# A change to a kernel

A Trainium2 kernel in Tile. Each change is traced through the code before it is run; then its result is given, and at the end why.

## The inputs

From the reference program:

~~~python
D_MODEL = 1024
BATCH = 1
SEQ = 256
DEPTH = 1
CONV_CH = 512
CONV_KERNEL = 31
ATTN_HEADS = 4
ATTN_HEAD_DIM = 64
ATTN_V_DIM = 2 * ATTN_HEAD_DIM
ATTN_WIDTH = ATTN_HEADS * ATTN_V_DIM
MIX_WIDTH = CONV_CH + ATTN_WIDTH
IN_COLS = 2 * CONV_CH + 3 * ATTN_WIDTH
N_EXPERTS = 32
TOP_K = 4
D_FF = D_MODEL
SWIGLU_LIMIT = 7.0
SWIGLU_ALPHA = 1.702
Q_BLOCK = 128
ROW_BLOCK = 256
N_MOD = 6
EPS = 1e-5
kernel_name = "hymba_conformer_diffattn_moe_adaln"
_drawn_inputs = setup_inputs
def setup_inputs(seed: int = 0) -> dict:
    key = jax.random.key(seed)
    ks = jax.random.split(key, 24)
    L, D, E = DEPTH, D_MODEL, N_EXPERTS
    n = lambda k, shape, s: jax.random.normal(k, shape, jnp.float32) * s
    return {
        "x": n(ks[0], (BATCH, SEQ, D), 1.0),
        "c": n(ks[1], (BATCH, D), 1.0),
        "w_ada": n(ks[2], (L, D, N_MOD * D), 0.5 * D ** -0.5),
        "b_ada": n(ks[3], (L, N_MOD * D), 0.02),
        "norm1_g": 1.0 + n(ks[4], (L, D), 0.02),
        "w_in": n(ks[5], (L, D, IN_COLS), D ** -0.5),
        "q_norm_g": 1.0 + n(ks[6], (L, ATTN_HEAD_DIM), 0.02),
        "k_norm_g": 1.0 + n(ks[7], (L, ATTN_HEAD_DIM), 0.02),
        "lambda_q1": n(ks[8], (L, ATTN_HEAD_DIM), 0.1),
        "lambda_k1": n(ks[9], (L, ATTN_HEAD_DIM), 0.1),
        "lambda_q2": n(ks[10], (L, ATTN_HEAD_DIM), 0.1),
        "lambda_k2": n(ks[11], (L, ATTN_HEAD_DIM), 0.1),
        "subln_g": 1.0 + n(ks[12], (L, ATTN_V_DIM), 0.02),
        "conv_w": n(ks[13], (L, CONV_KERNEL, CONV_CH), CONV_KERNEL ** -0.5),
        "conv_b": n(ks[14], (L, CONV_CH), 0.02),
        "conv_ln_g": 1.0 + n(ks[15], (L, CONV_CH), 0.02),
        "conv_ln_b": n(ks[16], (L, CONV_CH), 0.02),
        "w_out": n(ks[17], (L, MIX_WIDTH, D), MIX_WIDTH ** -0.5),
        "norm2_g": 1.0 + n(ks[18], (L, D), 0.02),
        "w_router": n(ks[19], (L, D, E), D ** -0.5),
        "b_router": n(ks[20], (L, E), 0.01),
        "w_gate_up": n(ks[21], (L, E, D, 2 * D_FF), D ** -0.5),
        "b_gate_up": n(ks[22], (L, E, 2 * D_FF), 0.02),
        "w_down": n(ks[23], (L, E, D_FF, D), D_FF ** -0.5),
        "b_down": n(jax.random.fold_in(key, 99), (L, E, D), 0.02),
    }
def setup_inputs(seed=0):
    import zlib
    import numpy as np
    out = dict(_drawn_inputs(seed))
    spreads = {}
    factors = {'norm1_g': 6.111,
     'q_norm_g': 8.0,
     'k_norm_g': 8.0,
     'lambda_q1': 3.524,
     'lambda_k1': 8.0,
     'lambda_q2': 8.0,
     'subln_g': 7.83,
     'conv_b': 8.0,
     'conv_ln_g': 8.0,
     'conv_ln_b': 8.0,
     'norm2_g': 3.878,
     'b_router': 4.593,
     'b_gate_up': 8.0,
     'b_down': 8.0}
    for name, (base, spread) in spreads.items():
        noise = np.random.default_rng([zlib.crc32(name.encode()), seed]).standard_normal(out[name].shape)
        drawn = base * np.exp(spread * noise) if base else spread * noise
        out[name] = __import__('jax').numpy.asarray(drawn.astype(out[name].dtype))
    for name, factor in factors.items():
        out[name] = (out[name] * factor).astype(out[name].dtype)
    return out
~~~

## The kernel

This version passes the check below.

~~~python
import concourse.bass as bass
import concourse.tile as tile
from concourse import mybir
F32 = mybir.dt.float32
BF = mybir.dt.bfloat16
I32 = mybir.dt.int32
AF = mybir.ActivationFunctionType
OP = mybir.AluOpType
AX = mybir.AxisListType
ET = mybir.EngineType
PSUM = bass.MemoryType.PSUM
T = 256
NT = 2
KD = 8
NE = 32
EPS = 1e-5
LAM0 = 0.2
SLOPES = [2.0 ** (-2 * (h + 1)) for h in range(4)]
PC = {}
_n = 0
for _name, _w in (("c", 8), ("n1", 8), ("n2", 8), ("bada", 48), ("cw", 124), ("cb", 4), ("lg", 4), ("lb", 4),
                  ("qg", 1), ("kg", 1), ("sg", 1), ("lam", 256), ("br", 32), ("wr", 256)):
    PC[_name] = (_n, _n + _w)
    _n += _w
NPAR = _n
def hybrid_layer(tc, xT_d, par_d, ada_d, win_d, wout_d, bgu_d, bdn_d, wgu_d, wdn_d, out_d):
    nc = tc.nc
    V, A, G, TE = nc.vector, nc.scalar, nc.gpsimd, nc.tensor
    opened = []
    def pool(**kw):
        p = tc.tile_pool(reuse_waits="tile", **kw)
        r = p.__enter__()
        opened.append((r, p))
        return r
    def close(r):
        i = [j for j, (a, _) in enumerate(opened) if a is r][0]
        opened.pop(i)[1].__exit__(None, None, None)
    cp = pool(name="keep", bufs=1, side="left")
    ringA = pool(name="ringA", bufs=8, side="left")
    ringW = pool(name="ringW", bufs=4, side="left")
    mid = pool(name="mid", bufs=1, side="left")
    early = pool(name="early", bufs=1, side="right")
    par = mid.tile([128, NPAR], F32, name="par")
    nc.sync.dma_start(par, par_d)
    xT = cp.tile([128, KD, T], F32, name="xT")
    for i in range(2):
        nc.sync.dma_start(xT[:, 4 * i:4 * i + 4], xT_d[:, 4 * i:4 * i + 4])
    def pc(name, i=None, j=None):
        a, b = PC[name]
        if i is None:
            return par[:, a:b]
        return par[:, a + i:a + (i + 1 if j is None else j)]
    def chunk(src, pl=ringA):
        t = pl.tile([128, 2048], F32, name="w")
        nc.sync.dma_start(t, src)
        return t
    ADA, WI, WO = {}, {}, {}
    def load_ada(s, q):
        ADA[s, q] = chunk(ada_d[s, q])
    pad = early.tile([128, 4, T + 31], F32, name="pad")
    acc = early.tile([128, 4, T], F32, name="acc")
    mean512 = early.tile([128, 128], F32, name="mean512")
    lp = early.tile([128, 2, 64], F32, name="lp")
    sq1 = early.tile([128, KD, T], F32, name="hT")
    qT = early.tile([128, 4, T], F32, name="qT")
    kT = early.tile([128, 4, T], F32, name="kT")
    alibi = early.tile([128, 4, NT, T], BF, name="alibi")
    bgu = early.tile([NE, 2048], F32, name="s8")
    vt = early.tile([128, NT, 512], F32, name="vt")
    b3m = early.tile([NE, 2048], BF, name="osb")
    dist = early.tile([128, NT, T], F32, name="sqq")
    for q in range(4):
        load_ada(1, q)
        load_ada(0, q)
        WI[0, q] = chunk(win_d[q])
    for c in range(2):
        WI[1, c] = chunk(win_d[4 + c])
    load_ada(4, 0)
    load_ada(4, 1)
    nc.sync.dma_start(bgu, bgu_d)
    for c in range(2):
        WI[2, c] = chunk(win_d[6 + c])
    load_ada(4, 2)
    load_ada(4, 3)
    for c in range(2):
        WI[3, c] = chunk(win_d[8 + c])
    fold_w = [ringW.tile([128, 2048], F32, name="w") for i in range(2)]
    for s in (3, 2):
        for q in range(4):
            load_ada(s, q)
    WO[0] = [chunk(wout_d[0, c], ringW) for c in range(2)]
    dgrid = mid.tile([128, 128], I32, name="dgrid")
    G.iota(dgrid, pattern=[[1, 128]], base=0, channel_multiplier=-1)
    iota = cp.tile([128, T], F32, name="iota")
    G.iota(iota, pattern=[[1, T]], base=1, channel_multiplier=0, allow_small_or_imprecise_dtypes=True)
    G.iota(dist, pattern=[[-128, NT], [1, T]], base=0, channel_multiplier=-1,
           allow_small_or_imprecise_dtypes=True)
    def rms_scale(ss, n, width, tag, between=lambda: None):
        m, r, t, u = [(cp if tag == "2" and i == 1 else mid).tile([128, width], I32 if i == 2 else F32, name=x + tag)
                      for i, x in enumerate(("rm", "rr", "rsi", "rsu"))]
        V.tensor_scalar(m, ss, 1.0 / n, EPS, op0=OP.mult, op1=OP.add)
        between()
        V.tensor_scalar(t, m.bitcast(I32), -0.5, 1597463007.0, op0=OP.mult, op1=OP.add)
        y = t.bitcast(F32)
        for i in range(3):
            V.tensor_tensor(u, y, y, OP.mult)
            between()
            V.scalar_tensor_tensor(u, u, -0.5, m, op0=OP.mult, op1=OP.mult)
            between()
            V.scalar_tensor_tensor(r if i == 2 else y, u, 1.5, y, op0=OP.add, op1=OP.mult)
            between()
        return r
    order = tc.manual_schedule(engines={ET.PE, ET.DVE, ET.Activation, ET.SP, ET.Pool})
    order.__enter__()
    zero = mid.tile([128, 512], BF, name="zero")
    V.memset(zero, 0.0)
    identf = cp.tile([128, 128], F32, name="identf")
    V.tensor_scalar(identf, dgrid, 0.0, None, op0=OP.is_equal)
    V.memset(mean512, 1.0 / 512)
    V.memset(pad[:, :, 0:15], 0.0)
    V.memset(pad[:, :, 15 + T:], 0.0)
    fold = mid.tile([128, 32], F32, name="fold")
    V.tensor_add(fold, identf[:, 0:32], identf[:, 32:64])
    V.tensor_add(fold, fold, identf[:, 64:96])
    V.tensor_add(fold, fold, identf[:, 96:128])
    cwp = mid.tile([128, 4, 32], F32, name="cwp")
    V.memset(cwp[:, :, 31:], 0.0)
    quad = mid.tile([128, 1], F32, name="quad")
    V.memset(quad, 0.0)
    for i in range(4):
        V.memset(quad[32 * i:32 * i + 1], 1.0)
    ps_c = pool(name="ps_c", bufs=1, space=PSUM, side="right")
    pcr = [ps_c.tile([128, 512], F32, name=f"cr{i}") for i in range(2)]
    for i in range(8):
        TE.matmul(pcr[i % 2], zero[:, 0:128], zero, start=True, stop=True)
    cs = mid.tile([128, KD], F32, name="cs")
    A.activation(cs, pc("c"), AF.Sigmoid)
    V.tensor_mul(cs, cs, pc("c"))
    V.tensor_copy(cwp[:, :, 0:31], pc("cw").rearrange("p (j i) -> p j i", i=31))
    crow = cp.tile([128, 1024], F32, name="crow")
    for h in range(2):
        for k in range(4):
            TE.transpose(pcr[h][:, k * 128:k * 128 + 128], cs[:, 4 * h + k:4 * h + k + 1].to_broadcast([128, 128]),
                         identf)
    for h in range(2):
        A.activation(crow[:, 512 * h:512 * h + 512], pcr[h], AF.Copy)
    modT = cp.tile([128, 6, KD], F32, name="modT")
    pcw = ps_c.tile([128, 4, 32], F32, name="ss")
    cwq = cwp.rearrange("p j (g s) -> p (j g) s", s=4)
    for b in range(4):
        for i in range(4):
            TE.matmul(pcw[32 * i:32 * i + 32, b], identf[:, 32 * b:32 * b + 32], cwq[:, :, i], start=True, stop=True)
    cwr = mid.tile([128, 4, 4, 8], F32, name="cwr")
    A.activation(cwr.rearrange("p b j g -> p b (j g)"), pcw, AF.Copy)
    def make_folds(i):
        V.tensor_tensor(fold_w[i].rearrange("p (n b c) -> p n b c", b=4, c=32),
                        fold[:, None, None, :].to_broadcast([128, 16, 4, 32]),
                        cwr[:, :, 2 * i:2 * i + 2].rearrange("p b j g -> p (j g) b")[:, :, :, None]
                        .to_broadcast([128, 16, 4, 32]), OP.mult)
    make_folds(1)
    def mod(s, q, halves=(0, 1)):
        for i in halves:
            w = ADA[s, q][:, i * 1024:i * 1024 + 1024]
            V.scalar_tensor_tensor(w, w, 1.0, crow, op0=OP.mult, op1=OP.mult,
                                   accum_out=modT[:, s, 2 * q + i:2 * q + i + 1])
        if 1 not in halves:
            return
        m = modT[:, s, 2 * q:2 * q + 2]
        V.tensor_add(m, m, pc("bada", 8 * s + 2 * q, 8 * s + 2 * q + 2))
    for q in range(4):
        part = slice(2 * q, 2 * q + 2)
        A.activation(sq1[:, part], xT[:, part], AF.Square)
    ssr = ps_c.tile([128, T], F32, name="ss")
    for k in range(KD):
        g = k % 4 * 32
        TE.matmul(ssr[g:g + 32], mean512[:, 0:32], sq1[:, k], start=k < 4, stop=k > 3)
    ssrow = mid.tile([128, T], F32, name="ssrow")
    A.activation(ssrow, ssr, AF.Copy)
    ss1 = ps_c.tile([128, NT], F32, name="ss")
    for t in range(NT):
        TE.matmul(ss1[:, t:t + 1], ssrow[:, t * 128:t * 128 + 128], quad, start=True, stop=True)
    a1 = mid.tile([128, KD], F32, name="a1")
    def scale1(q):
        ks = slice(2 * q, 2 * q + 2)
        V.scalar_tensor_tensor(a1[:, ks], modT[:, 1, ks], 1.0, pc("n1", 2 * q, 2 * q + 2), op0=OP.add, op1=OP.mult)
    r1 = rms_scale(ss1, 2, NT, "1")
    mod(1, 0)
    scale1(0)
    mod(0, 0)
    rb = ps_c.tile([128, T], F32, name="rb")
    for t in range(NT):
        TE.transpose(rb[:, t * 128:t * 128 + 128], r1[:, t:t + 1].to_broadcast([128, 128]), identf)
    hT = early.tile([128, KD, T], F32, name="hT")
    def norm_x(q):
        ks = slice(2 * q, 2 * q + 2)
        V.tensor_mul(hT[:, ks], xT[:, ks], rb[:, None, :].to_broadcast([128, 2, T]))
    def make_h(q):
        for k in range(2 * q, 2 * q + 2):
            if k % 2:
                A.activation(hT[:, k], hT[:, k], AF.Identity, scale=a1[:, k:k + 1], bias=modT[:, 0, k:k + 1])
            else:
                V.tensor_scalar(hT[:, k], hT[:, k], a1[:, k:k + 1], modT[:, 0, k:k + 1],
                                op0=OP.mult, op1=OP.add)
    pcv = [ps_c.tile([128, 2, T], F32, name=f"cv{j}") for j in range(4)]
    def conv_in(q, j):
        for g in range(2):
            for kk in range(2):
                k = 2 * q + kk
                o = kk * 1024 + g * 512 + j * 128
                TE.matmul(pcv[j][:, g], WI[0, q][:, o:o + 128], hT[:, k], start=k == 0 and g == 0,
                          stop=k == KD - 1, skip_group_check=True)
    JS = (2, 3, 1, 0)
    XS = {}
    def spread(j):
        XS[j] = early.tile([128, 4, T + 28], F32, name="xs", bufs=2)
        for b in range(4):
            px = ps_s.tile([128, T + 28], F32, name="pt", bufs=2)
            for i in range(4):
                TE.matmul(px[32 * i:32 * i + 32], identf[:, 32 * b:32 * b + 32],
                          pad[:, j, i:i + T + 28], start=True, stop=True)
            A.activation(XS[j][:, b], px, AF.Copy)
    def conv(j):
        pcn = ps_s.tile([128, T], F32, name="pc")
        for g in range(8):
            for b in range(4):
                o = (j % 2 * 8 + g) * 128 + b * 32
                TE.matmul(pcn[32 * b:32 * b + 32], fold_w[j // 2][:, o:o + 32], XS[j][:, b, 4 * g:4 * g + T],
                          start=g == 0, stop=g == 7)
        A.activation(acc[:, j], pcn, AF.Identity, bias=pc("cb", j))
    tiny = mid.tile([128, 1], F32, name="tiny")
    def table(f):
        A.activation(tiny, identf[:, 0:1], f)
    b3 = cp.tile([96, 2048], BF, name="b3")
    identb = mid.tile([128, 128], BF, name="identb")
    before = mid.tile([128, 128], BF, name="before")
    onesb = mid.tile([128, 128], BF, name="onesb")
    ehot = cp.tile([96, NE], BF, name="ehot")
    eh = early.tile([96, 3, NE], F32, name="eh")
    lam = mid.tile([128, 2], F32, name="lam")
    gq8 = mid.tile([128, 1], F32, name="gq8")
    sg8 = mid.tile([128, 1], F32, name="sg8")
    for q in range(4):
        if q:
            mod(1, q)
            scale1(q)
            mod(0, q)
        norm_x(q)
        make_h(q)
        if q == 0:
            A.activation(dist, dist, AF.Abs)
        elif q == 1:
            for h in range(2):
                A.activation(alibi[:, h], dist, AF.Copy, scale=-SLOPES[h])
        elif q == 2:
            for h in range(2, 4):
                A.activation(alibi[:, h], dist, AF.Copy, scale=-SLOPES[h])
        else:
            table(AF.Sigmoid)
        for j in JS:
            conv_in(q, j)
            if q == 3:
                sg = early.tile([128, T], F32, name="qn", bufs=2)
                A.activation(sg, pcv[j][:, 1], AF.Sigmoid)
                V.tensor_mul(pad[:, j, 15:15 + T], pcv[j][:, 0], sg)
                if j == JS[1]:
                    make_folds(0)
    close(ps_c)
    ps_s = pool(name="ps_s", bufs=1, space=PSUM, side="right")
    mixT = mid.tile([128, KD, T], F32, name="mixT")
    pall = early.tile([128, 8, T], F32, name="s8")
    osb = early.tile([128, 8, 128], F32, name="osb")
    PQ, SQ = {}, {}
    def proj(w, t):
        PQ[w, t] = ps_s.tile([128, 512], F32, name="pq", bufs=4)
        for k in range(KD):
            TE.matmul(PQ[w, t], hT[:, k, t * 128:t * 128 + 128],
                      WI[1 + w, k // 4][:, (k % 4) * 512:(k % 4) * 512 + 512], start=k == 0, stop=k == KD - 1)
    def head_squares(w, t):
        if t == 0:
            SQ[w] = mid.tile([128, NT, 8], F32, name=f"sq{w}")
        sq = early.tile([128, 512], F32, name="sqq")
        A.activation(sq, PQ[w, t], AF.Square)
        V.tensor_reduce(SQ[w][:, t], sq.rearrange("p (g i) -> p g i", i=64), axis=AX.X, op=OP.add)
    def head_norm(w):
        r = rms_scale(SQ[w].rearrange("p a b -> p (a b)"), 64, 16, f"q{w}")
        for t in range(NT):
            qn = early.tile([128, 8, 64], F32, name="qn", bufs=2)
            V.tensor_mul(qn, PQ[w, t].rearrange("p (g i) -> p g i", i=64),
                         r[:, 8 * t:8 * t + 8, None].to_broadcast([128, 8, 64]))
            PQ[w, t] = qn
    def head_turn(w, t):
        qn = PQ[w, t]
        tp = ps_s.tile([128, 4, 128], F32, name="pt", bufs=2)
        for h in range(4):
            TE.transpose(tp[:, h], qn[:, 2 * h:2 * h + 2].rearrange("p a b -> p (a b)"), identf)
        ts = slice(t * 128, t * 128 + 128)
        A.activation((qT, kT)[w][:, :, ts], tp, AF.Copy, scale=(gq8, pc("kg"))[w])
    SC, SM = {}, {}
    def scores(h):
        SC[h] = sp = [ps_s.tile([128, NT, T], F32, name="pq", bufs=4) for c in range(2)]
        for t in range(NT):
            for c in range(2):
                cs_ = slice(64 * c, 64 * c + 64)
                TE.matmul(sp[c][:, t], qT[cs_, h, t * 128:t * 128 + 128], kT[cs_, h], start=t == 0, stop=False,
                          skip_group_check=True)
        for c in range(2):
            TE.matmul(sp[c], identb, alibi[:, h], start=False, stop=True, skip_group_check=True)
    def softmax(h):
        sp = SC.pop(h)
        nm = early.tile([128, 2, NT], F32, name="nm", bufs=2)
        for c in range(2):
            V.tensor_reduce(nm[:, c], sp[c], axis=AX.X, op=OP.max, negate=True)
        p1 = early.tile([128, NT, T], F32, name="p1", bufs=2)
        sm = early.tile([128, 2, NT], F32, name="smx", bufs=2)
        for c in range(2):
            for t in range(NT):
                A.activation(p1[:, t] if c else pall[:, 2 * h + t], sp[c][:, t], AF.Exp, bias=nm[:, c, t:t + 1],
                             accum_out=sm[:, c, t:t + 1])
        SM[h] = p1, sm
    def difference(h):
        p1, sm = SM.pop(h)
        V.reciprocal(sm, sm)
        V.tensor_mul(sm[:, 1], sm[:, 1], nlam.to_broadcast([128, NT]))
        for t in range(NT):
            p0 = pall[:, 2 * h + t]
            V.tensor_scalar(p0, p0, sm[:, 0, t:t + 1], None, op0=OP.mult)
            V.scalar_tensor_tensor(p0, p1[:, t], sm[:, 1, t:t + 1], p0, op0=OP.mult, op1=OP.add)
    PO = {}
    def turn_p(h):
        for u in (2 * h, 2 * h + 1):
            pt = ps_s.tile([128, NT, 128], F32, name="pt", bufs=2)
            for kt in range(NT):
                TE.transpose(pt[:, kt], pall[:, u, kt * 128:kt * 128 + 128], identf)
            A.activation(pall[:, u], pt.rearrange("p a b -> p (a b)"), AF.Copy)
    def attend(u):
        h = u // 2
        if u % 4 == 0:
            PO[u // 4] = ps_s.tile([128, 4, 128], F32, name="po")
        po = PO[u // 4][:, u % 4]
        for kt in range(NT):
            TE.matmul(po, pall[:, u, kt * 128:kt * 128 + 128], vt[:, kt, h * 128:h * 128 + 128], start=kt == 0, stop=kt == NT - 1)
    def head_out(i, **kw):
        sq = early.tile([128, 4, 128], F32, name="sqq")
        A.activation(sq, PO[i], AF.Square)
        ss = mid.tile([128, 4], F32, name="sso", bufs=2)
        V.tensor_reduce(ss, sq, axis=AX.X, op=OP.add)
        ro = rms_scale(ss, 128, 4, f"o{i}", **kw)
        V.tensor_mul(osb[:, 4 * i:4 * i + 4], PO[i], ro[:, :, None].to_broadcast([128, 4, 128]))
    def head_mix(h):
        pt = ps_s.tile([128, NT, 128], F32, name="pt", bufs=2)
        for t in range(NT):
            TE.transpose(pt[:, t], osb[:, 2 * h + t], identf)
        A.activation(mixT[:, 4 + h], pt.rearrange("p a b -> p (a b)"), AF.Copy, scale=sg8)
    proj(0, 0)
    spread(2)
    head_squares(0, 0)
    mod(4, 0)
    V.tensor_scalar(identb, dgrid, 0.0, None, op0=OP.is_equal)
    V.tensor_scalar(before, dgrid, 0.0, None, op0=OP.is_gt)
    V.memset(onesb, 1.0)
    V.tensor_scalar(gq8, pc("qg"), 0.125, None, op0=OP.mult)
    V.tensor_scalar(sg8, pc("sg"), 1.0 - LAM0, None, op0=OP.mult)
    proj(0, 1)
    conv(2)
    spread(3)
    A.activation(b3[0:32], bgu, AF.Copy)
    mod(4, 1)
    head_squares(0, 1)
    head_norm(0)
    proj(1, 0)
    conv(3)
    spread(1)
    V.tensor_sub(bgu, bgu, b3[0:32])
    A.activation(b3m, bgu, AF.Copy)
    for t in range(NT):
        head_turn(0, t)
    mod(4, 2)
    head_squares(1, 0)
    V.tensor_sub(bgu, bgu, b3m)
    A.activation(b3[32:64], b3m, AF.Copy)
    A.activation(b3[64:96], bgu, AF.Copy)
    proj(1, 1)
    spread(0)
    mod(4, 3)
    for i in range(2):
        V.tensor_mul(lp[:, i], pc("lam", 128 * i, 128 * i + 64), pc("lam", 128 * i + 64, 128 * i + 128))
    V.tensor_reduce(lam, lp, axis=AX.X, op=OP.add)
    head_squares(1, 1)
    head_norm(1)
    A.activation(lam, lam, AF.Exp)
    nlam = mid.tile([128, 1], F32, name="nlam")
    V.tensor_sub(nlam, lam[:, 1:2], lam[:, 0:1])
    V.tensor_scalar(nlam, nlam, -LAM0, None, op0=OP.add)
    proj(2, 0)
    for t in range(NT):
        head_turn(1, t)
    scores(0)
    A.activation(vt[:, 0], PQ[2, 0], AF.Copy)
    mod(3, 0)
    proj(2, 1)
    softmax(0)
    A.activation(vt[:, 1], PQ[2, 1], AF.Copy)
    scores(1)
    mod(3, 1, (0,))
    difference(0)
    conv(1)
    softmax(1)
    turn_p(0)
    scores(2)
    mod(3, 1, (1,))
    difference(1)
    conv(0)
    WO[1] = [chunk(wout_d[1, c], ringW) for c in range(2)]
    for q in range(4):
        load_ada(5, q)
    mu = ps_s.tile([128, T], F32, name="pc")
    for j in JS:
        TE.matmul(mu, mean512, acc[:, j], start=j == JS[0], stop=j == JS[-1])
    softmax(2)
    turn_p(1)
    for u in range(4):
        attend(u)
    scores(3)
    V.tensor_sub(acc, acc, mu[:, None, :].to_broadcast([128, 4, T]))
    sqc = early.tile([128, 4, T + 31], F32, name="pad")
    A.activation(sqc[:, :, :T], acc, AF.Square)
    difference(2)
    softmax(3)
    vsr = ps_s.tile([128, T], F32, name="pc")
    for j in range(4):
        TE.matmul(vsr[32 * j:32 * j + 32], mean512[:, 0:32], sqc[:, j, :T], start=True, stop=True)
    vrow = mid.tile([128, T], F32, name="ssrow")
    A.activation(vrow, vsr, AF.Copy)
    vs = ps_s.tile([128, 2], F32, name="pc")
    for t in range(NT):
        TE.matmul(vs[:, t:t + 1], vrow[:, t * 128:t * 128 + 128], quad, start=True, stop=True)
    turn_p(2)
    rv = rms_scale(vs, 1, NT, "c")
    rbc = ps_s.tile([128, T], F32, name="pc")
    for t in range(NT):
        TE.transpose(rbc[:, t * 128:t * 128 + 128], rv[:, t:t + 1].to_broadcast([128, 128]), identf)
    difference(3)
    table(AF.Sigmoid)
    for j in range(4):
        V.tensor_mul(acc[:, j], acc[:, j], rbc)
        A.activation(sqc[:, j, :T], acc[:, j], AF.Sigmoid, scale=pc("lg", j), bias=pc("lb", j))
        V.tensor_scalar(acc[:, j], acc[:, j], pc("lg", j), pc("lb", j), op0=OP.mult, op1=OP.add)
    for j in range(4):
        V.tensor_mul(mixT[:, j], acc[:, j], sqc[:, j, :T])
    head_out(0)
    turn_p(3)
    for u in range(4, 8):
        attend(u)
    po4 = [ps_s.tile([128, 2, T], F32, name="pq", bufs=4) for i in range(4)]
    def out_proj(d, i, ks, first=False, last=False):
        for k in ks:
            o = (k % 2) * 1024 + d * 128
            TE.matmul(po4[d // 2][:, d % 2], WO[i][k // 2][:, o:o + 128], mixT[:, 4 * i + k],
                      start=first and k == 0 and d % 2 == 0, stop=last and k == 3, skip_group_check=True)
    a2 = cp.tile([128, KD], F32, name="a2")
    for d in range(2):
        out_proj(d, 0, range(4), True)
    head_out(1)
    for h in range(2):
        head_mix(h)
    mod(3, 2)
    for d in range(2, 6):
        out_proj(d, 0, range(4), True)
    V.scalar_tensor_tensor(a2, modT[:, 4], 1.0, pc("n2"), op0=OP.add, op1=OP.mult)
    wr = mid.tile([128, KD, NE], F32, name="wr")
    V.tensor_mul(wr, pc("wr").rearrange("p (k e) -> p k e", e=NE), a2[:, :, None].to_broadcast([128, KD, NE]))
    mod(3, 3)
    for h in (2, 3):
        head_mix(h)
    for d in (6, 7):
        out_proj(d, 0, range(4), True)
    sh2 = modT[:, 3]
    rbias = mid.tile([128, NE], F32, name="rbias")
    sb = ps_s.tile([128, NE], F32, name="pc")
    for k in range(KD):
        TE.matmul(sb, sh2[:, k:k + 1].to_broadcast([128, 128]), pc("wr", 32 * k, 32 * k + 32),
                  start=k == 0, stop=k == KD - 1)
    mod(2, 0)
    mod(2, 1)
    V.tensor_add(rbias, sb, pc("br"))
    for i in range(3):
        V.tensor_scalar(eh[:, i], dgrid[:96, :NE], -32.0 * i, None, op0=OP.is_equal)
    V.tensor_add(eh[:, 0], eh[:, 0], eh[:, 1])
    V.tensor_add(ehot, eh[:, 0], eh[:, 2])
    close(early)
    ringB = pool(name="ringB", bufs=7, side="right")
    late = pool(name="late", bufs=1, side="right")
    pattern = [ringA] * 8 + [ringB] * 7 + [ringW] * 4
    counter = [0]
    def wtile():
        pl = pattern[(counter[0]) % len(pattern)]
        counter[0] += 1
        return pl.tile([128, 2048], F32, name="w")
    def wchunk(src):
        t = wtile()
        nc.sync.dma_start(t, src)
        return t
    x2 = xT
    xtok = cp.tile([128, NT, 1024], F32, name="xtok")
    ss2 = ps_s.tile([128, 2], F32, name="po")
    pl = ps_s.tile([128, NT, NE], F32, name="pc")
    S2 = {}
    s2all = late.tile([128, T], F32, name="s2all")
    ones1 = late.tile([128, 1], F32, name="ones1")
    G.memset(ones1, 1.0)
    def residual(d):
        V.scalar_tensor_tensor(x2[:, d], po4[d // 2][:, d % 2], modT[:, 2, d:d + 1], xT[:, d],
                               op0=OP.mult, op1=OP.add)
        if d:
            S2[d] = late.tile([128, T], F32, name="s2", bufs=2)
        A.activation(S2[d] if d else s2all, x2[:, d], AF.Square)
    def add_squares(d):
        V.tensor_add(s2all, s2all, S2[d])
    def route(d):
        for t in range(NT):
            ts = slice(t * 128, t * 128 + 128)
            TE.matmul(pl[:, t], x2[:, d, ts], wr[:, d], start=d == 0 and t == 0, stop=d == KD - 1,
                      skip_group_check=True)
    def squares(s2, first):
        for t in range(NT):
            TE.matmul(ss2[:, t:t + 1], s2[:, t * 128:t * 128 + 128], ones1, start=first and t == 0, stop=not first,
                      skip_group_check=True)
    def turn_x(t, q):
        px = ps_s.tile([128, 4, 128], F32, name="pt", bufs=2)
        for i in range(4):
            TE.transpose(px[:, i], x2[:, 4 * q + i, t * 128:t * 128 + 128], identf)
        A.activation(xtok[:, t, q * 512:q * 512 + 512], px.rearrange("p a b -> p (a b)"), AF.Copy)
    MODS = {0: (2, 2), 1: (2, 3), 3: (5, 0), 4: (5, 1), 6: (5, 2), 5: (5, 3)}
    before_d = None
    for d in (0, 1, 2, 3, 4, 6, 5, 7):
        out_proj(d, 1, range(4), last=True)
        residual(d)
        if d in MODS:
            mod(*MODS[d])
        if before_d is not None:
            route(before_d)
            if before_d:
                add_squares(before_d)
        before_d = d
        if d in (6, 7):
            turn_x(d - 6, 0)
    squares(s2all, True)
    route(KD - 1)
    squares(S2[7], False)
    for t in range(NT):
        turn_x(t, 1)
    warm = ps_s.tile([128, 512], F32, name="pt", bufs=2)
    for i in range(8):
        TE.matmul(warm, zero[:, 0:128], zero, start=True, stop=True)
    r2 = rms_scale(ss2, 1024, NT, "2")
    L = cp.tile([128, NT, NE], F32, name="L")
    m8 = cp.tile([128, NT, 8], F32, name="m8")
    mk = cp.tile([128, NT, NE], F32, name="mk")
    eq = mid.tile([128, NT, NE], F32, name="eq")
    need = mid.tile([128, NT], F32, name="need")
    cum = mid.tile([128, NT, NE], F32, name="cum")
    ge = cp.tile([128, NT, NE], F32, name="ge")
    nmx = cp.tile([128, NT], F32, name="nmx")
    gs = cp.tile([128, NT], F32, name="gs")
    mkb = mid.tile([128, NT, NE], BF, name="mkb")
    for t in range(NT):
        V.scalar_tensor_tensor(L[:, t], pl[:, t], r2[:, t:t + 1], rbias, op0=OP.mult, op1=OP.add)
    for t in range(NT):
        V.max(m8[:, t], L[:, t])
    fourth = m8[:, :, 3:4].to_broadcast([128, NT, NE])
    V.tensor_tensor(eq, L, fourth, OP.is_equal)
    V.tensor_tensor(mk, L, fourth, OP.is_gt)
    V.tensor_reduce(need, mk, axis=AX.X, op=OP.add, negate=True)
    for t in range(NT):
        V.tensor_tensor_scan(cum[:, t], eq[:, t], eq[:, t], 0.0, op0=OP.add, op1=OP.max)
    V.tensor_scalar(need, need, 4.0, None, op0=OP.add)
    for t in range(NT):
        V.scalar_tensor_tensor(eq[:, t], cum[:, t], need[:, t:t + 1], eq[:, t], op0=OP.is_le, op1=OP.mult)
    V.tensor_add(mkb, mk, eq)
    pp = ps_s.tile([128, 3, NE], F32, name="pt", bufs=2)
    TE.matmul(pp[:, 0], before, mkb[:, 0], start=True, stop=True)
    TE.matmul(pp[:, 1], onesb, mkb[:, 0], start=True, stop=False)
    TE.matmul(pp[:, 1], before, mkb[:, 1], start=False, stop=True)
    TE.matmul(pp[:, 2], onesb, mkb[:, 0], start=True, stop=False)
    TE.matmul(pp[:, 2], onesb, mkb[:, 1], start=False, stop=True)
    warm = ps_s.tile([128, 512], F32, name="pt", bufs=2)
    for i in range(6):
        TE.matmul(warm, zero[:, 0:128], zero, start=True, stop=True)
    V.tensor_add(mk, mk, eq)
    pos = cp.tile([128, NT, NE], F32, name="pos")
    V.scalar_tensor_tensor(pos, pp[:, 0:2], 1.0, mk, op0=OP.add, op1=OP.mult)
    counts = cp.tile([1, NE + 2], F32, name="counts")
    V.tensor_copy(counts[:, :NE], pp[0:1, 2])
    cnt = cp.tile([1, NE + 2], I32, name="cnt")
    XG, S, O, PP = {}, {}, {}, {}
    def affine(dst, src, k):
        if k % 2:
            A.activation(dst, src, AF.Identity, scale=a2[:, k:k + 1], bias=sh2[:, k:k + 1])
        else:
            V.tensor_scalar(dst, src, a2[:, k:k + 1], sh2[:, k:k + 1], op0=OP.mult, op1=OP.add)
    def hots(es, name, weight):
        hot = wk.tile([128, NT, 2, 64], F32, name=name)
        for t in range(NT):
            for i, e in enumerate(es):
                V.tensor_scalar(hot[:, t, i], iota[:, 0:64], pos[:, t, e:e + 1], weight(t, e),
                                op0=OP.is_equal, op1=OP.mult)
        return hot.rearrange("p a b c -> p a (b c)")
    def gate_hots(es):
        return hots(es, "hotg", lambda t, e: ge[:, t, e:e + 1])
    def prep_hot(p):
        PP[p] = hots((2 * p, 2 * p + 1), "hot", lambda t, e: r2[:, t:t + 1])
        XG[p] = wk.tile([128, KD, 128], F32, name="xg", bufs=2)
    def gather(p, q, tag="misc"):
        px = ps_e.tile([128, 4, 128], F32, name=tag)
        for i in range(4):
            k = 4 * q + i
            for t in range(NT):
                TE.matmul(px[:, i], xtok[:, t, k * 128:k * 128 + 128], PP[p][:, t], start=t == 0, stop=t == NT - 1)
        return px
    def gathered(p, q, px):
        for i in range(4):
            affine(XG[p][:, 4 * q + i], px[:, i], 4 * q + i)
    def prep_s(p, hot, tag="pg"):
        px = ps_e.tile([128, NT, 128], F32, name=tag)
        for t in range(NT):
            TE.transpose(px[:, t], hot[:, t], identf)
        S[p] = wk.tile([128, NT, 128], F32, name="s", bufs=2)
        A.activation(S[p], px, AF.Copy)
    def scatter(p):
        for d in range(KD):
            TE.matmul(Y[d // 2][:, d % 2], O[p][:, d * 128:d * 128 + 128], S[p].rearrange("p a b -> p (a b)"),
                      start=False, stop=False, skip_group_check=True)
    def scatter_one(d):
        TE.matmul(Y[d // 2][:, d % 2], O[NE // 2 - 1][0:64, d * 128:d * 128 + 128],
                  S[NE // 2 - 1].rearrange("p a b -> p (a b)")[0:64], start=False, stop=False, skip_group_check=True)
    def bias(e, g, tag=None):
        P = ps_e.tile([128, 512], F32, name=tag or ("pg", "pu")[g])
        for n in range(2):
            o = g * 1024 + n * 512
            TE.matmul(P[64 * n:64 * n + 64], ehot[:, e:e + 1].to_broadcast([96, 64]), b3[:, o:o + 512],
                      start=True, stop=False)
        return P
    def gate_up(P, xg, W, between=None):
        for k in range(KD):
            if between:
                between(k)
            for n in range(2):
                o = (k % 2) * 1024 + n * 512
                TE.matmul(P[64 * n:64 * n + 64], xg[:, k], W[k // 2][:, o:o + 512], start=False, stop=k == KD - 1)
        return P
    def act_g(P, sg=None):
        gp = wk.tile([128, 512], F32, name="gp")
        V.tensor_scalar(gp, P, 7.0, None, op0=OP.min)
        if sg is None:
            sg = wk.tile([128, 512], F32, name="sg")
        A.activation(sg, gp, AF.Sigmoid, scale=1.702)
        V.tensor_mul(sg, gp, sg)
        return sg
    def act_u(P, sg, out=None):
        y = wk.tile([128, 512], F32, name="gp")
        V.tensor_scalar(y, P, -7.0, 7.0, op0=OP.max, op1=OP.min)
        out = y if out is None else out
        V.scalar_tensor_tensor(out, y, 1.0, sg, op0=OP.add, op1=OP.mult)
        return out
    def turn(y, yT=None):
        px = ps_e.tile([128, 4, 128], F32, name="pu")
        for j in range(4):
            TE.transpose(px[:, j], y[:, j * 128:j * 128 + 128], identf)
        if yT is None:
            yT = wk.tile([128, 4, 128], F32, name="yT")
        A.activation(yT[:, 0:2], px[:, 0:2], AF.Copy)
        V.tensor_copy(yT[:, 2:4], px[:, 2:4])
        return yT
    def down_part(W, f, n):
        if W is LAST:
            return W[2 * n + f // 4][:, (f % 4) * 512:(f % 4) * 512 + 512]
        o = (f % 2) * 1024 + n * 512
        return W[f // 2][:, o:o + 512]
    def down(yT, W):
        P = ps_e.tile([128, 512], F32, name="pd")
        for f in range(8):
            for n in range(2):
                half, j = divmod(f, 4)
                TE.matmul(P[64 * n:64 * n + 64], yT[:, j, half * 64:half * 64 + 64], down_part(W, f, n),
                          start=f == 0, stop=f == 7)
        return P
    def extra_hot(e, b):
        hot = wk.tile([128, NT, 64], F32, name="hx")
        for t in range(NT):
            V.tensor_scalar(hot[:, t], iota[:, 64 * b:64 * b + 64], pos[:, t, e:e + 1], r2[:, t:t + 1],
                            op0=OP.is_equal, op1=OP.mult)
        return hot
    def extra_gate(e, b, W, hot):
        xg = more2.rearrange("p (k s) -> p k s", k=KD)
        for q, tag in enumerate(("misc", "pd")):
            px = ps_e.tile([128, 4, 64], F32, name=tag)
            for i in range(4):
                k = 4 * q + i
                for t in range(NT):
                    TE.matmul(px[:, i], xtok[:, t, k * 128:k * 128 + 128], hot[:, t], start=t == 0, stop=t == NT - 1)
            for i in range(4):
                affine(xg[:, 4 * q + i], px[:, i], 4 * q + i)
        hg = more1.rearrange("p (t c s) -> p t c s", t=NT, c=2)
        for t in range(NT):
            V.tensor_scalar(hg[:, t], iota[:, None, 64 * b:64 * b + 64].to_broadcast([128, 2, 64]),
                            pos[:, t, e:e + 1], ge[:, t, e:e + 1], op0=OP.is_equal, op1=OP.mult)
        act_g(gate_up(bias(e, 0), xg, W), more3)
        px = ps_e.tile([128, NT, 128], F32, name="misc")
        for t in range(NT):
            TE.transpose(px[:, t], more1[:, t * 128:t * 128 + 128], identf)
        A.activation(more1.rearrange("p (a b) -> p a b", a=NT), px, AF.Copy)
    def extra_up(e, W):
        xg = more2.rearrange("p (k s) -> p k s", k=KD)
        act_u(gate_up(bias(e, 1, "pg"), xg, W), more3, more3)
    def extra_down(W):
        P = down(turn(more3, more2.rearrange("p (a b) -> p a b", a=4)), W)
        V.tensor_copy(more2[0:64], P[0:64])
        A.activation(more2[64:128], P[64:128], AF.Copy)
        for d in range(KD):
            hs = slice(d // 4 * 64, d // 4 * 64 + 64)
            TE.matmul(Y[d // 2][:, d % 2], more2[hs, (d % 4) * 128:(d % 4) * 128 + 128], more1[hs],
                      start=False, stop=False, skip_group_check=True)
    def extra(e, b, W, D):
        extra_gate(e, b, W[0:4], extra_hot(e, b))
        extra_up(e, W[4:8])
        extra_down(D)
    def count(i, engines=(ET.PE, ET.Activation, ET.DVE)):
        return nc.values_load(cnt[0:1, i:i + 1], engines=engines, min_val=0, max_val=2 * T,
                              skip_runtime_bounds_check_because="a count of tokens")
    LAST = []
    def expert_weights(e, again=False):
        gu = [wchunk(wgu_d[e, c // 4, c % 4]) for c in range(8)]
        if e < NE - 1 or again:
            return gu, [wchunk(wdn_d[e, c]) for c in range(4)]
        for n in range(2):
            for g in range(2):
                t = wtile()
                for c in range(2):
                    nc.sync.dma_start(t.rearrange("p (f d) -> p f d", d=512)[:, 2 * c:2 * c + 2],
                                      wdn_d[e, 2 * g + c].rearrange("p (f d) -> p f d", d=1024)[:, :, 512 * n:512 * n + 512])
                LAST.append(t)
        return gu, LAST
    close(late)
    close(ps_s)
    close(mid)
    wk = pool(name="work", bufs=1, side="left")
    ps_y = pool(name="ps_y", bufs=1, space=PSUM, side="left")
    ps_e = pool(name="ps_e", bufs=1, space=PSUM, side="right")
    more1 = wk.tile([128, 256], F32, name="more1")
    more2 = wk.tile([128, 512], F32, name="more2")
    more3 = wk.tile([128, 512], F32, name="more3")
    Y = [ps_y.tile([128, 2, T], F32, name=f"y{i}") for i in range(4)]
    prep_hot(0)
    first = [gather(0, 0), gather(0, 1, "pd")]
    for q in range(2):
        gathered(0, q, first[q])
    PG = bias(0, 0)
    V.tensor_reduce(counts[:, NE:NE + 1], counts[:, :NE], axis=AX.X, op=OP.max)
    V.tensor_scalar(counts[:, NE + 1:], counts[:, NE - 1:NE], 64.0, counts[:, NE:NE + 1], op0=OP.add, op1=OP.max)
    V.tensor_copy(cnt, counts)
    V.tensor_scalar(nmx, m8[:, :, 0], -1.0, None, op0=OP.mult)
    for t in range(NT):
        A.activation(ge[:, t], L[:, t], AF.Exp, bias=nmx[:, t:t + 1])
    V.tensor_mul(ge, ge, mk)
    V.tensor_reduce(gs, ge, axis=AX.X, op=OP.add)
    V.reciprocal(gs, gs)
    V.tensor_mul(ge, ge, gs[:, :, None].to_broadcast([128, NT, NE]))
    bdn = wk.tile([NE, 1024], F32, name="o")
    nc.gpsimd.dma_start(bdn, bdn_d)
    gT = wk.tile([NE, T], F32, name="s", bufs=2)
    def turn_gates(k):
        if k == 6:
            pgt = ps_e.tile([128, T], F32, name="pu")
            for t in range(NT):
                TE.transpose(pgt[0:32, t * 128:t * 128 + 128], ge[:, t], identf)
            V.tensor_copy(gT, pgt[0:32])
    for e in range(NE):
        p, i = divmod(e, 2)
        W, D = expert_weights(e)
        xg = XG[p][:, :, 64 * i:64 * i + 64]
        hx = extra_hot(e, 1)
        sg = act_g(gate_up(PG, xg, W[0:4], None if e else turn_gates))
        n = count(e)
        with tc.If(n > 64):
            extra_gate(e, 1, W[0:4], hx)
        if i == 0 and p + 1 < NE // 2:
            prep_hot(p + 1)
        last = e == NE - 1
        if e == NE - 2:
            hotg = gate_hots((e, e + 1))
            hotd = hots((e + 1, e + 1), "hot", lambda t, e: ge[:, t, e:e + 1])
        elif i == 1 and not last:
            hotg = gate_hots((e - 1, e))
        y = act_u(gate_up(bias(e, 1), xg, W[4:8], scatter_one if last else None), sg)
        if last:
            prep_s(p + 1, hotd, "misc")
        if e == NE - 2 or i == 1 and not last:
            prep_s(p, hotg)
        if p + 1 < NE // 2:
            px = gather(p + 1, i)
        yT = turn(y)
        if p + 1 < NE // 2:
            gathered(p + 1, i, px)
        with tc.If(n > 64):
            extra_up(e, W[4:8])
        if i == 0 and p:
            scatter(p - 1)
        if e == 0:
            for d in range(KD):
                TE.matmul(Y[d // 2][:, d % 2], bdn[:, d * 128:d * 128 + 128], gT, start=d % 2 == 0, stop=False,
                          skip_group_check=True)
        if last:
            break
        PG = bias(e + 1, 0)
        P = down(yT, D)
        if i == 0:
            O[p] = wk.tile([128, 1024], F32, name="o")
        for h in range(2):
            dst = O[p][64 * i:64 * i + 64, 512 * h:512 * h + 512]
            if h == 0:
                V.tensor_copy(dst, P[0:64])
            else:
                A.activation(dst, P[64:128], AF.Copy)
        with tc.If(n > 64):
            extra_down(D)
    def add_out(d):
        V.scalar_tensor_tensor(x2[:, d], Y[d // 2][:, d % 2], modT[:, 5, d:d + 1], x2[:, d],
                               op0=OP.mult, op1=OP.add)
        if d % 2:
            nc.sync.dma_start(out_d[:, d - 1:d + 1], x2[:, d - 1:d + 1])
    ends = []
    for h in range(2):
        P = ps_e.tile([128, 512], F32, name=("pd", "pg")[h])
        for f in range(8):
            half, j = divmod(f, 4)
            o = f % 2 * 64
            TE.matmul(P[o:o + 64], yT[:, j, half * 64:half * 64 + 64], down_part(D, f, h), start=f < 2, stop=f > 5)
        o = wk.tile([128, 512], F32, name=("gp", "sg")[h])
        V.tensor_copy(o[:, 0:256], P[:, 0:256])
        A.activation(o[:, 256:512], P[:, 256:512], AF.Copy)
        ends.append(o)
    for d in range(KD):
        j = d % 4
        TE.matmul(Y[d // 2][:, d % 2], ends[d // 4][:, j * 128:j * 128 + 128], S[p + 1].rearrange("p a b -> p (a b)"),
                  start=False, stop=d % 2 == 1, skip_group_check=True)
        if d % 2:
            add_out(d - 1)
            add_out(d)
    every = (ET.PE, ET.Activation, ET.DVE, ET.SP)
    nil = wk.tile([128, 256], F32, name="hot").bitcast(BF)
    V.memset(nil, 0.0)
    late_n = count(NE + 1, every)
    with tc.If(late_n > 128):
        for j in range(4):
            TE.matmul(Y[j].rearrange("p a b -> p (a b)"), nil[:, 0:128], nil, start=True, stop=False,
                      skip_group_check=True)
    with tc.If(n > 64):
        extra_down(D)
    most_n = count(NE, every)
    with tc.If(most_n > 128):
        for e in range(NE):
            n = count(e, every)
            with tc.If(n > 128):
                W, D = expert_weights(e, True)
                extra(e, 2, W, D)
                with tc.If(n > 192):
                    extra(e, 3, W, D)
    with tc.If(late_n > 128):
        for d in range(KD):
            add_out(d)
    order.__exit__(None, None, None)
    for r, p in reversed(opened):
        p.__exit__(None, None, None)
def kernel(**inputs):
    import numpy as np
    import concourse.bacc as bacc
    from concourse.bass_utils import run_bass_kernel_spmd
    a = {k: np.asarray(v) for k, v in inputs.items()}
    def cols(v):
        return v.reshape(-1, 128).T
    def rows(v):
        return np.broadcast_to(v.reshape(1, -1), (128, v.size))
    par = np.concatenate([
        cols(a["c"][0]), cols(a["norm1_g"][0]), cols(a["norm2_g"][0]), cols(a["b_ada"][0]),
        a["conv_w"][0].reshape(31, 4, 128).transpose(2, 1, 0).reshape(128, 124),
        cols(a["conv_b"][0]), cols(a["conv_ln_g"][0]), cols(a["conv_ln_b"][0]),
        np.concatenate([a["q_norm_g"][0]] * 2)[:, None], np.concatenate([a["k_norm_g"][0]] * 2)[:, None],
        a["subln_g"][0][:, None],
        rows(np.concatenate([a[f"lambda_{n}"][0] for n in ("q1", "k1", "q2", "k2")])),
        rows(a["b_router"][0]),
        a["w_router"][0].reshape(8, 128, 32).transpose(1, 0, 2).reshape(128, 256)], axis=1)
    w_in = a["w_in"][0]
    win = np.empty((10, 128, 2048), np.float32)
    win[:4] = w_in[:, :1024].reshape(4, 2, 128, 1024).transpose(0, 2, 1, 3).reshape(4, 128, 2048)
    win[4:] = w_in[:, 1024:].reshape(2, 4, 128, 3, 512).transpose(3, 0, 2, 1, 4).reshape(6, 128, 2048)
    arrays = {
        "xT": a["x"][0].reshape(256, 8, 128).transpose(2, 1, 0),
        "par": par,
        "ada": a["w_ada"][0].T.reshape(6, 4, 2, 128, 1024).transpose(0, 1, 3, 2, 4).reshape(6, 4, 128, 2048),
        "win": win,
        "wout": a["w_out"][0].reshape(2, 2, 2, 128, 1024).transpose(0, 1, 3, 2, 4).reshape(2, 2, 128, 2048),
        "bgu": a["b_gate_up"][0],
        "bdn": a["b_down"][0],
        "wgu": a["w_gate_up"][0].reshape(32, 4, 2, 128, 2, 1024).transpose(0, 4, 1, 3, 2, 5)
                                .reshape(32, 2, 4, 128, 2048),
        "wdn": a["w_down"][0].reshape(32, 4, 2, 128, 1024).transpose(0, 1, 3, 2, 4).reshape(32, 4, 128, 2048),
    }
    arrays = {f"in_{k}_dram": np.ascontiguousarray(v) for k, v in arrays.items()}
    nc = bacc.Bacc("TRN2", target_bir_lowering=False, num_devices=1)
    args = [nc.dram_tensor(k, v.shape, mybir.dt.from_np(v.dtype), kind="ExternalInput").ap()
            for k, v in arrays.items()]
    args.append(nc.dram_tensor("out_0_dram", (128, 8, 256), F32, kind="ExternalOutput").ap())
    with tile.TileContext(nc) as tc:
        hybrid_layer(tc, *args)
    r = run_bass_kernel_spmd(nc, [arrays], core_ids=[0])
    got = np.asarray(r.results[0]["out_0_dram"])
    return np.ascontiguousarray(got.transpose(2, 1, 0)).reshape(1, 256, 1024)
~~~

## The check

Each version is built for the chip and then run in the instruction-level simulator with its race detector on. The run must end, and the outputs must be finite and agree with the reference within bounds. A version can fail by a data race, a semaphore race, a deadlock, NaN or inf, wrong values, a read of memory that it has not written, or a refusal by the build. The simulator fills memory that was never written with NaN and refuses most reads of bytes that still belong to an earlier tile. Tile gives a tile its slot at its first write; tiles of one tag take their slots in the order in which the code first writes them, while other ready work may be reordered; a deadlock over slots is found when the kernel is built.

## Change 1, to the kernel above

~~~diff
--- before.py
+++ after.py
@@ -684,6 +684,40 @@
                 TE.matmul(P[64 * n:64 * n + 64], yT[:, j, half * 64:half * 64 + 64], down_part(W, f, n),
                           start=f == 0, stop=f == 7)
         return P
+    def bias_q(e, g):
+        P = ps_e.tile([128, 2, 256], F32, name=("pg", "pu")[g])
+        for q in range(4):
+            o = g * 1024 + q * 256
+            TE.matmul(P[32 * q:32 * q + 32], ehot[:, e:e + 1].to_broadcast([96, 32]),
+                      b3[:, None, o:o + 256].to_broadcast([96, 2, 256]), start=True, stop=False,
+                      skip_group_check=True)
+        return P
+    def gate_up_q(P, xg, W, m, between=None):
+        def part(b):
+            for k in range(KD):
+                if between and not b:
+                    between(k)
+                for q in range(4):
+                    o = (k % 2) * 1024 + q * 256
+                    TE.matmul(P[32 * q:32 * q + 32, b], xg[:, k, 32 * b:32 * b + 32], W[k // 2][:, o:o + 256],
+                              start=False, stop=k == KD - 1 and b == 0, skip_group_check=True)
+        with tc.If(m > 32):
+            part(1)
+        part(0)
+        return P.rearrange("p b c -> p (b c)")
+    def down_q(yT, W, m):
+        P = ps_e.tile([128, 2, 256], F32, name="pd")
+        def part(b):
+            for f in range(8):
+                for q in range(4):
+                    o = (f % 2) * 1024 + q * 256
+                    TE.matmul(P[32 * q:32 * q + 32, b], yT[:, 2 * b + f % 2, f // 2 * 32:f // 2 * 32 + 32],
+                              W[f // 2][:, o:o + 256], start=f == 0 and b == 0, stop=f == 7,
+                              skip_group_check=True)
+        part(0)
+        with tc.If(m > 32):
+            part(1)
+        return P
     def extra_hot(e, b):
         hot = wk.tile([128, NT, 64], F32, name="hx")
         for t in range(NT):
@@ -754,7 +788,7 @@
     first = [gather(0, 0), gather(0, 1, "pd")]
     for q in range(2):
         gathered(0, q, first[q])
-    PG = bias(0, 0)
+    PG = bias_q(0, 0)
     V.tensor_reduce(counts[:, NE:NE + 1], counts[:, :NE], axis=AX.X, op=OP.max)
     V.tensor_scalar(counts[:, NE + 1:], counts[:, NE - 1:NE], 64.0, counts[:, NE:NE + 1], op0=OP.add, op1=OP.max)
     V.tensor_copy(cnt, counts)
@@ -778,20 +812,27 @@
         p, i = divmod(e, 2)
         W, D = expert_weights(e)
         xg = XG[p][:, :, 64 * i:64 * i + 64]
+        last = e == NE - 1
         hx = extra_hot(e, 1)
-        sg = act_g(gate_up(PG, xg, W[0:4], None if e else turn_gates))
+        if last:
+            sg = act_g(gate_up(PG, xg, W[0:4]))
+        else:
+            m = count(e, (ET.PE,))
+            sg = act_g(gate_up_q(PG, xg, W[0:4], m, None if e else turn_gates))
         n = count(e)
         with tc.If(n > 64):
             extra_gate(e, 1, W[0:4], hx)
         if i == 0 and p + 1 < NE // 2:
             prep_hot(p + 1)
-        last = e == NE - 1
         if e == NE - 2:
             hotg = gate_hots((e, e + 1))
             hotd = hots((e + 1, e + 1), "hot", lambda t, e: ge[:, t, e:e + 1])
         elif i == 1 and not last:
             hotg = gate_hots((e - 1, e))
-        y = act_u(gate_up(bias(e, 1), xg, W[4:8], scatter_one if last else None), sg)
+        if last:
+            y = act_u(gate_up(bias(e, 1), xg, W[4:8], scatter_one), sg)
+        else:
+            y = act_u(gate_up_q(bias_q(e, 1), xg, W[4:8], m), sg)
         if last:
             prep_s(p + 1, hotd, "misc")
         if e == NE - 2 or i == 1 and not last:
@@ -811,16 +852,17 @@
                           skip_group_check=True)
         if last:
             break
-        PG = bias(e + 1, 0)
-        P = down(yT, D)
+        PG = bias(e + 1, 0) if e == NE - 2 else bias_q(e + 1, 0)
+        P = down_q(yT, D, m)
         if i == 0:
             O[p] = wk.tile([128, 1024], F32, name="o")
-        for h in range(2):
-            dst = O[p][64 * i:64 * i + 64, 512 * h:512 * h + 512]
-            if h == 0:
-                V.tensor_copy(dst, P[0:64])
-            else:
-                A.activation(dst, P[64:128], AF.Copy)
+        for b in range(2):
+            for q in range(4):
+                dst = O[p][64 * i + 32 * b:64 * i + 32 * b + 32, 256 * q:256 * q + 256]
+                if q % 2:
+                    A.activation(dst, P[32 * q:32 * q + 32, b], AF.Copy)
+                else:
+                    V.tensor_copy(dst, P[32 * q:32 * q + 32, b])
         with tc.If(n > 64):
             extra_down(D)
     def add_out(d):
~~~

### Trace

1. The hunks in order.
   - Hunk 1 adds `bias_q` (tags `"pg"`/`"pu"`, tile `[128, 2, 256]` F32), `gate_up_q` (same tiles, with block 1 under `tc.If(m > 32)`) and `down_q` (tag `"pd"`, with block 1 under `tc.If(m > 32)`).
   - Hunk 2 makes the first `PG` come from `bias_q(0, 0)`.
   - Hunk 3 moves `last` up, adds `m = count(e, (ET.PE,))`, and switches gate and up to the new helpers for every expert but 31.
   - Hunk 4 switches the next `PG`, replaces `down` by `down_q`, and replaces two 64-partition copies into `O[p]` by eight 32-partition copies.

2. Shape and bank of the new tiles. `[128, 2, 256]` F32 is 2*256*4 = 2048 bytes per partition, exactly one PSUM bank. The old `[128, 512]` was also 2048. The tags are unchanged, so the pool does not grow.

3. `bias_q`: is each matmul legal, and does it seed both blocks?
   - For q=0, the output is `P[0:32]`, 2x256 = 512 columns. The stationary operand is `ehot[:, e:e+1]` broadcast to 96x32, and the moving operand is `b3[:, None, o:o+256]` repeated twice, 96x512 in bf16.
   - For q=3, the output starts at partition 96, and o = g*1024+768 ends at 1024 or 2048, inside `b3`'s 2048 columns.
   - Output starts 0/32/64/96 are valid column tiles.
   - `start=True` clears bits in that bank and quadrant only; the Trainium skill's PSUM page gives the zero region as bank x written quadrants. The four groups therefore do not disturb each other.
   - All 512 columns of all 128 partitions are written by the four matmuls.

4. `gate_up_q` ordering: block 1 accumulates before block 0, both with `start=False`.
   - The bits are already set by the bias, so both add. Trip k=0, q=0 reads `xg[:, 0, 32:64]` and `W[0][:, 0:256]`. k=7, q=3 reads `W[3]` from 1024+768 = 1792 to 2048. All are in bounds.
   - With m <= 32, block 1 holds the bias alone, which is written and finite. `act_g` and `act_u` read all 512 columns, and every one was written by `bias_q` outside any branch.
   - `stop` never fires on block 1. The checks are skipped, and `last_mm` has no hardware effect by the PSUM page. No fault here.

5. `turn_gates` at e=0: is it still called once, outside the branch? `if between and not b` calls it only in `part(0)`, which is traced outside the `If`. At k=6 it writes `pgt` under `"pu"`. The next `"pu"` tile is `bias_q(0, 1)`, written later in program order. This closes on `part(0)`.

6. `m = count(e, (ET.PE,))`: who writes `cnt`? `V.tensor_copy(cnt, counts)` stands before the loop, and `count` reads `cnt[0:1, e:e+1]`, written there. All instructions inside the new branches are `TE.matmul`, so the PE value alone is enough. The value stays live until `down_q` of the same trip.

7. Layout through `turn`.
   - y sits at partition 32q+s, column 256b+c, for feature 256q+c and slot 32b+s. The transpose of columns j*128 gives `px[c%128, j, 32q+s]` with j = 2b + c//128.
   - `down_q` takes `yT[:, 2*b + f % 2, f // 2 * 32 : +32]`. For f=5, b=1 that is j=3 and columns 64:96, so q=2 and features 640..767, which is K tile 5.
   - The weight is `W[2][:, 1024 + 256q ...]`, row tile 5. This agrees.
   - `O` rows 64i+32b+s and columns 256q match what `scatter` expects.

8. Expert 31: `PG = bias(e + 1, 0) if e == NE - 2` keeps the old layout for the old `gate_up`, and `LAST` is read only by `down_part`. `last` is now defined before its first use. Consistent.

9. `down_q`, block 0. f=0 has `start=f == 0 and b == 0`, which clears the bits over the whole bank in quadrant q and overwrites columns 0..255. Later trips up to f=7 add into the same 256 columns. Columns 256..511 receive no data from this part. The PSUM page states that only bits are cleared, and that bytes the matmul does not write keep their old data.

10. `down_q`, block 1. With m > 32, f=0 has `start=False` on clear bits, so it overwrites columns 256..511 and f=1..7 add. Correct. With m <= 32, nothing runs. Is there another writer of `P[:, 1]`? No bias goes into `"pd"`: `b_down` enters `Y` through `bdn` and `gT`. There is no memset either. The tile's second half is then unwritten on that path.

11. Is that half read anyway? The new copies are unconditional: `for b in range(2): for q in range(4): ... P[32 * q:32 * q + 32, b]`. At b=1, q=0, `V.tensor_copy` reads `P[0:32, 1]`; at q=1, `A.activation` reads `P[32:64, 1]`. Neither is inside `tc.If(m > 32)`. The read meets whatever the one-buffer `"pd"` slot held before. For e=0 that bank was fully written by `gather(0, 1, "pd")`, an earlier tile, so those bytes still belong to it.

12. Does any expert take the path? There are 256 tokens and 4 selections, 1024 in all, over 32 experts: a mean of 32. For experts 0..30 all to exceed 32, they would need at least 31*33 = 1023 of the 1024, leaving at most one for expert 31. A drawn router with a bias spread does not produce that. Some of experts 0..30 therefore have m <= 32, probably many, and the first such trip reads the stale half.

13. Would the numbers be harmed? Slots 32..63 of such an expert match no position, so their rows of `S` are zero, and a finite stale value contributes zero. This is why the code can look harmless on numbers, but the check refuses the read itself. NaN is not the first symptom where the bank was previously filled by another tile.

14. Copies: partition starts 64i+32b and 32q are multiples of 32, and each copy has one PSUM input and an SBUF output. DVE and ACT touch different quadrants of one bank, which the PSUM page measures as clean. No collision arises here.

15. Weighing. Layout, bias seeding, bank bits and bounds in the new matmuls close. The one fault is the unconditional read of `P[32 * q:32 * q + 32, 1]` after a conditional write in `down_q`. It depends on counts that almost certainly include values of 32 or less, and not on the schedule. The forecast is a refused read of bytes still holding an earlier `"pd"` tile. The residual chance of passing is that the simulator regards those bytes as owned by the new tile after its `start`.

Verdict before the run: it reads memory that it has not written, or goes out of bounds (chance of passing: 9 in 100).

### Result

The version read memory that it had not written, or went out of bounds.

~~~text
RuntimeError: Attempt to read data for psum tensor pd_1718 (id: 98) accessed memory that's potentially conflicting with
  - pd_1382 (line 614, 
~~~

## Trying a fix

Steps 9 to 11 found it: `pd_1718` is likely the new `P` of `down_q`, `pd_1382` an earlier tile of tag `"pd"`. The line behind 614 is cut off. The repair must give `P[:, 1]` finite contents outside the branch; zeroing there leaves PE's skip intact.

~~~diff
--- before.py
+++ after.py
@@ -708,4 +708,5 @@
     def down_q(yT, W, m):
         P = ps_e.tile([128, 2, 256], F32, name="pd")
+        V.memset(P[:, 1], 0.0)
         def part(b):
             for f in range(8):
~~~

The memset writes all 128 partitions of block 1 before any branch, so both paths read bytes of the new tile. The later `start` clears bits, not data: with m > 32 the first matmul overwrites the zeros, otherwise zeros reach `O`. The tile stays one bank. The memset waits only for earlier readers of `"pd"`, so no cycle appears. The remaining risk is a later fault, in the PE-only branches or in the values, that the refused read hid. Chance of passing: 83 in 100.

The patched version passed the check.

The run confirms that written zeros in `P[:, 1]` are enough, with the branch on PE kept; the patched version was not run on a chip. It cures the fault. It adds an order: `part(0)` now waits for a DVE write, also when m > 32.

"The memset waits only for earlier readers" is too narrow: it also waits behind earlier DVE work, whose queue is strict FIFO. "The repair must give `P[:, 1]` finite contents" is too strict: by the code, copies of block 1 under the same condition, with zeros written to those rows of `O` beforehand, would not read an earlier tile's bytes either (not run).

## Why change 1 failed

The rule that decides is the check's: most reads of bytes that still belong to an earlier tile are refused, these copies' among them, whatever weight the values get later. Before the change, `down` wrote both 64-partition halves of its `[128, 512]` tile outside any branch, so every byte that the copies into `O[p]` read was the tile's own.

On a chip (not run) the code indicates no harm: the leftovers are finite products, and slots 32..63 of such an expert match no `pos`, so their rows of `S` are zero. Only the checker objects.

The trace in hindsight. Step 11 decided it, and steps 9 and 10 hold: block 0 gives columns 256..511 no data, and with m <= 32 the failing version had no writer for them. Counted up from the first hunk's position, the message's line number falls on the `px` line of `gather`, which bears out the earlier tile that step 11 named.

Step 12 could only argue that some expert has at most 32 tokens. A conflict with the gather's tile points to expert 0 itself, since a full write by expert 0 would have replaced those bytes. `extra_gate` also has a `"pd"` tile, but it fills 4*64 = 256 columns and leaves block 1 alone.

The result settles step 15's doubt: `start` on block 0 does not hand block 1's bytes to the new tile. The patched version shows that a plain DVE write does.

To carry over. When a change puts part of a tile's writes under a runtime `tc.If`, check that every read of that part is under that condition or one that implies it, or that the tile itself was written there beforehand; zero weights downstream do not satisfy a checker that refuses an earlier tile's bytes.
